# A change to a kernel

A Trainium2 kernel in raw Bass. Each change is traced through the code before it is run; then its result is given, and at the end why.

## The inputs

From the reference program:

~~~python
D_MODEL = 1024
BATCH = 1
SEQ = 256
DEPTH = 2
DEC_BATCH = 8
DEC_SEQ = 1
PAST_LEN = 2048
PAGE_SIZE = 128
MIX_WIDTH = D_MODEL
HG_WIDTH = 3 * D_MODEL // 8
HG_DK = 64
HG_DV = 64
HG_HEADS = HG_WIDTH // HG_DV
RET_WIDTH = 3 * D_MODEL // 8
RET_DV = 64
RET_HEADS = RET_WIDTH // RET_DV
RET_DK = RET_DV // 2
RET_QK = RET_HEADS * RET_DK
S5_WIDTH = MIX_WIDTH - HG_WIDTH - RET_WIDTH
S5_GROUP = 16
S5_GROUPS = S5_WIDTH // S5_GROUP
S5_STATE = 64
D_FF = 4 * D_MODEL
IN_WIDTH = 4 * HG_WIDTH + 2 * RET_QK + 2 * RET_WIDTH + S5_WIDTH
CHUNK = 16
ROPE_BASE = 10000.0
EPS = 1e-5
ALPHA = (2.0 * DEPTH) ** 0.25
BETA = (8.0 * DEPTH) ** -0.25
kernel_name = "hymba_hgrn2_retnet_s5_deepnorm_step"
~~~

The reference program's inputs, by name, type and shape:

~~~text
x_prompt: float32 [1, 256, 1024]
x_sample: float32 [8, 1, 1024]
state_hgrn: float32 [2, 8, 6, 64, 64]
state_ret: float32 [2, 8, 6, 32, 64]
state_s5_re: float32 [2, 8, 16, 64]
state_s5_im: float32 [2, 8, 16, 64]
w_in: float32 [2, 1024, 2944]
hgrn_lb_logits: float32 [2, 384]
hgrn_norm_w: float32 [2, 64]
ret_norm_w: float32 [2, 384]
s5_log_dt: float32 [2, 16]
s5_a_re: float32 [2, 16, 64]
s5_a_im: float32 [2, 16, 64]
s5_b_re: float32 [2, 16, 64, 16]
s5_b_im: float32 [2, 16, 64, 16]
s5_c_re: float32 [2, 16, 16, 64]
s5_c_im: float32 [2, 16, 16, 64]
s5_d: float32 [2, 256]
s5_glu_w: float32 [2, 256, 256]
s5_glu_b: float32 [2, 256]
w_out: float32 [2, 1024, 1024]
ln1_w: float32 [2, 1024]
ln1_b: float32 [2, 1024]
w_up: float32 [2, 1024, 4096]
w_down: float32 [2, 4096, 1024]
ln2_w: float32 [2, 1024]
ln2_b: float32 [2, 1024]
~~~

## The kernel

This version passes the check below. Parts that the changes do not touch are left out, as marked.

~~~python
from contextlib import ExitStack
import numpy as np
import concourse.bass as bass
from concourse import mybir
ALU = mybir.AluOpType
ACT = mybir.ActivationFunctionType
F32 = mybir.dt.float32
F32R = mybir.dt.float32r
U8 = mybir.dt.uint8
DEPTH = 2
D_MODEL = 1024
SEQ = 256
NSAMP = 8
PAST_LEN = 2048
T = SEQ + NSAMP
KT = D_MODEL // 128
HEADS = 6
DV = 64
HG_FT = HEADS * DV // 128
# ... lines 20 to 26 left out
S5_CHUNKS = SEQ // S5_STEP
# ... lines 28 to 52 left out
    return DOWN_A + KT + FF_HALF + (c - DOWN_B) // 2
N_TILES = tile_index(N_CHUNKS - 1) + 1
PV = {}
_at = 0
for _name, _n in (("log_dt", 8), ("a_re", 8), ("a_im", 8), ("d", 2), ("glu_b", 2), ("hg_norm", 1), ("ret_norm", 3),
                  ("ln1_w", 8), ("ln1_b", 8), ("ln2_w", 8), ("ln2_b", 8), ("logits", 3)):
# ... lines 59 to 68 stand in the diff
MATS = 512 + 512 + 512 + 512
PLAN = [{c: [] for c in range(N_CHUNKS)} for _ in range(DEPTH)]
def _plan(step, *names, layers=range(DEPTH)):
    for layer in layers:
        PLAN[layer][step] += names
# ... lines 74 to 83 left out
_plan(10, *[("s5_tab_in", 0, _t) for _t in range(4)], layers=(0,))
_plan(11, *[("s5_tab_near", 0, _h) for _h in range(2)], layers=(0,))
for _l in range(DEPTH):
    _plan(S5_FROM[_l], ("s5_sel",), layers=(_l,))
    _plan(S5_FROM[_l] + 1, ("s5_in", 0), layers=(_l,))
    _plan(S5_FROM[_l] + 2, ("s5_in", 1), layers=(_l,))
    _plan((14, 5)[_l], ("s5_in_sample",), layers=(_l,))
for _l in range(DEPTH):
    _s = LATER[_l]
    _plan(FIRST_LEVEL[_l] - 1, ("hg_first", 0), ("hg_first", 1), layers=(_l,))
    _plan(FIRST_LEVEL[_l], ("hg_first", 2), layers=(_l,))
    for _r in range(1, 7):
        _plan(8 + _s + _r, *[("hg_level", _r, _h) for _h in range(2)], layers=(_l,))
    _plan(11, ("tr_hi", 0), ("tr_hi", 1), ("tr_hi_sample",), ("tr_hk_sample",), layers=(_l,))
    _plan((14, 5)[_l], ("s5_out", 0), layers=(_l,))
    _plan((15, 6)[_l], ("s5_out", 1), layers=(_l,))
    _plan((15, 7)[_l], ("s5_out_sample",), layers=(_l,))
    for _f in range(3):
        _plan(13 + _s + _f, ("hg_kv", _f), layers=(_l,))
    _plan((18, 10)[_l], ("glu", 0), ("glu", 1), layers=(_l,))
    _plan(15 + _s, ("hg_far", 0), ("hg_far", 1), layers=(_l,))
    _plan(16, ("tr_rk", 0), ("tr_rk", 1), ("ret_score", 0), ("ret_score", 1), layers=(_l,))
    _plan(16 + _s, ("tr_hkd", 0), ("tr_hkd", 1), layers=(_l,))
    _plan(17 + _s, *[("hg_o_sample", _f) for _f in range(3)], layers=(_l,))
# ... lines 108 to 114 stand in the diff
_plan(22, ("ret_mu", 0), ("ret_mu", 1), ("ret_mu", 2))
_plan(22, ("hg_rs", 0), ("hg_rs", 1), ("hg_rs", 2), layers=(0,))
_plan(OUT0, ("ret_var",), ("ret_rs", 0), ("ret_rs", 1), ("ret_rs", 2))
_plan(DOWN_B + 5, ("ln2_shift", 0), ("ln2_shift", 1))
SUMMED = KT - 2
_plan(DOWN_B + 13, ("ln2_mu", "sum"))
_plan(N_CHUNKS - 1, ("ln2_mu", KT - 2), ("ln2_sq", "sum"), ("ln2_sq", KT - 2), ("ln2_mu", KT - 1), ("ln2_sq", KT - 1))
_plan(OUT0 + 2, ("ln1_shift", 0))
_plan(OUT0 + 3, ("ln1_shift", 1))
_plan(OUT0 + 6, ("ln1_sq", 0), ("ln1_sq", 1), ("ln1_mu", 2), ("ln1_sq", 2))
_plan(OUT0 + 7, ("ln1_mu", 3), ("ln1_sq", 3))
BEHIND_SEVEN = 4
_plan(UP_A, *[(_n, _k) for _k in range(4, KT) for _n in ("ln1_mu", "ln1_sq")])
# ... lines 128 to 136 stand in the diff
            **{"ln2_" + _n: lambda u: [u[:1]] if u[1] == "sum" else [] for _n in ("mu", "sq")},
            "hg_first": lambda u: [("hg_level", 0, h) for h in range(2)] if u[1] == 0 else []}
UNIT_ORDER = [(_l, u) for _l in range(DEPTH) for c in range(N_CHUNKS) for u in PLAN[_l][c] for u in UNITS_OF.get(u[0], lambda u: [u])(u)]
UNIT_AT = {u: n for n, u in enumerate(UNIT_ORDER)}
BY_ROW_TILE = ("hg_level", "hg_far", "ret_score")
UNITS_DONE = {}
for _at in UNIT_ORDER:
    if _at[1][0] not in BY_ROW_TILE:
        UNITS_DONE[_at] = len(UNITS_DONE) + 1
MIX_BANKS = 4
UNSPLIT = (tuple(_c for _c in range(OUT0 + 2) if _c != RG + 1), tuple(range(12, OUT0 + 2)))
# ... lines 148 to 154 stand in the diff
    with ExitStack() as ctx:
        def sb(name, shape, dt=F32):
            return ctx.enter_context(nc.sbuf_tensor(name, shape, dt))
        def sem(name):
            return ctx.enter_context(nc.semaphore(name))
        w_raw = sb("w_raw", [128, RAW_SLOTS, CHUNK])
        w_high = sb("w_high", [128, SPLIT_SLOTS, CHUNK], F32R)
        w_low = sb("w_low", [128, SPLIT_SLOTS, CHUNK], F32R)
        a_high = sb("a_high", [128, KT, T], F32R)
        a_low = sb("a_low", [128, KT, T], F32R)
        X1 = sb("X1", [128, KT, T])
        MIX = sb("MIX", [128, KT, T])
        rot = sb("rot", [128, 2, S5_TILES, S5_CHUNKS])
        mag_step = sb("mag_step", [128, S5_TILES, S5_CHUNKS])
        s5_near = sb("s5_near", [128, S5_TILES, 128])
        consts = sb("consts", [128, N_CV])
        masks = sb("masks", [128, PACKED_LEVELS, BLOCK], U8)
        vecs = sb("vecs", [128, DEPTH, N_PV])
        mats = sb("mats", [128, MATS])
        s5x0 = sb("s5x0", [128, DEPTH, 2, S5_TILES, NSAMP])
        Cs = sb("Cs", [128, S5_TILES, 32])
        s5xs = sb("s5xs", [128, 2, S5_TILES, NSAMP])
        s5fin = sb("s5fin", [128, 2, S5_TILES])
        par = sb("par", [128, 20, DEPTH, S5_TILES])
        low = sb("low", [128, 8, HG_FT])
        st_p = sb("st_p", [128, 5, DV])
        S_hg = sb("S_hg", [128, HG_FT, NSAMP, DV])
        S_rt = sb("S_rt", [128, 2, NSAMP, DV])
# ... lines 183 to 189 stand in the diff
                def msb(name, shape, dt=F32):
                    return mixers.enter_context(nc.sbuf_tensor(name, shape, dt))
                scratch = msb("scratch", [128, 8448])
                Kg = msb("Kg", [128, HG_FT, T])
                Qg = msb("Qg", [128, HG_FT, T])
# ... lines 195 to 210 left out
        def flat(a, b):
            return scratch[:, a:b]
# ... lines 213 to 220 left out
        P1, P2, P3 = flat(0, 512), flat(512, 1024), flat(1024, 1536)
        U_step = flat(1536, 2048).rearrange("p (q s k) -> p q s k", q=4, s=2)
        s5_end = flat(2048, 3072).rearrange("p (r j k) -> p r j k", r=2, j=S5_TILES)
        s5tmp = flat(0, 256).rearrange("p (i r j t) -> p i r j t", i=2, r=2, j=S5_TILES)
        U_wide = flat(8192, 8256).rearrange("p (h q t) -> p h q t", h=2, q=4)
        kt_hg = flat(0, 768).rearrange("p (a b) -> p a b", a=2)
        far = flat(768, 1536).rearrange("p (a b c) -> p a b c", a=2, b=3)
        kt_rt = flat(3072, 3584).rearrange("p (a b) -> p a b", a=2)
        qs_rt = flat(2048, 3072).rearrange("p (a b v) -> p a b v", a=2, b=NSAMP)
        qdec = [flat(3072 + 1536 * i, 3840 + 1536 * i).rearrange("p (a b) -> p a b", a=3) for i in range(2)]
        kdec = [flat(3840 + 1536 * i, 4608 + 1536 * i).rearrange("p (a b) -> p a b", a=3) for i in range(2)]
# ... lines 232 to 237 stand in the diff
        Gg = X1[:, 3:6, :].rearrange("p a b -> p (a b)")[:, 0:3 * SEQ].rearrange("p (a b) -> p a b", a=3)
        Vf, Y = MIX[:, 0:6, :], MIX[:, 6:8, :]
        sq0 = flat(KT * T, KT * T + T)
        sq_r = flat(KT * T + T, KT * T + 2 * T)
        ln1_shift, ln1_d, ln1_rs = (late[:, 4874 + T * i:4874 + T * i + T] for i in range(3))
        pre_high = [pre_a[:, k, :] for k in range(KT)]
        pre_low = [pre_a[:, KT, :], pre_a[:, KT + 1, :]] + [pre_x[:, WIDE * i:WIDE * i + WIDE] for i in range(KT - 2)]
        sq = flat(0, KT * T).rearrange("p (a b) -> p a b", a=KT)
        def cv(name):
            a, n = CV[name]
            return consts[:, a:a + n]
# ... lines 249 to 254 left out
        ident = cv("ident")
        decay = cv("decay").rearrange("p (h t) -> p h t", h=HEADS)
        k_decay = cv("k_decay").rearrange("p (a b) -> p a b", a=2)
# ... lines 258 to 263 left out
        s5_pow_in = (by_power(flat(6144, 8192)), by_power(MIX[:, :, :].rearrange("p a b -> p (a b)")[:, 0:2048]))
        tab_tmp = (flat(0, 1536), V_tok[:, :, :, :].rearrange("p a b c -> p (a b c)"))
        turns = (flat(6144, 8192), MIX[:, :, :].rearrange("p a b -> p (a b)")[:, 0:2048])
# ... lines 267 to 279 left out
        unit_done = sem("unit_done")
# ... lines 281 to 304 left out
        hrs_ready = sem("hrs_ready")
        rrs_ready = sem("rrs_ready")
# ... lines 307 to 381 left out
        def wait_unit(eng, l, name):
# ... lines 383 to 389 left out
            else:
                eng.wait_ge(unit_done, UNITS_DONE[l, name])
        def bank(l, name):
            return mix_bank[unit_index(l, name) % MIX_BANKS]
# ... lines 394 to 509 left out
        def _(pe):
            def unit(l, name):
                g = unit_index(l, name)
                need(pe, unit_free[g % MIX_BANKS], g // MIX_BANKS)
                return mix_bank[g % MIX_BANKS]
            def s5_tab_in(l, u):
# ... lines 516 to 522 left out
                mm.then_inc(unit_done, 1)
            def s5_tab_near(l, u):
# ... lines 525 to 534 left out
                mm.then_inc(unit_done, 1)
            def s5_sel(l, u):
# ... lines 537 to 542 left out
                mm.then_inc(unit_done, 1)
            def s5_in(l, u):
# ... lines 545 to 549 left out
                for jj in range(4):
                    for r in range(2):
                        at = 256 * r + 64 * jj
                        mm = pe.matmul(b[:, at:at + 64], tab_in[:, 4 * h + jj, r, :], U_step[:, jj, h, :], start=True, stop=True)
                mm.then_inc(unit_done, 1)
            def s5_in_sample(l, u):
# ... lines 556 to 558 left out
                for r in range(2):
                    for h in range(2):
                        at = 64 * r + 32 * h
                        mm = pe.matmul(b[:, at:at + 32], B_s5[:, h, r, :], U_wide[:, h, :, :].rearrange("p q t -> p (q t)"), start=True, stop=True)
                mm.then_inc(unit_done, 1)
            def s5_out(l, u):
# ... lines 565 to 567 left out
                for s in (u[1],):
                    for t in range(S5_STEP):
# ... lines 570 to 572 left out
                        for r in range(2):
                            for q in range(4):
                                o = y5_bank[32 * q:32 * q + 32, s, 64 * t + 1:64 * t + 64]
                                mm = pe.matmul(o, tab_out[:, r, 4 * s + q, t + 1, :], s5_end[:, r, 4 * s + q, 0:63], start=False, stop=(r == 1),
                                               tile_position=(0, 32 * q))
                if u[1]:
                    mm.then_inc(y5_done, 1)
            def s5_out_sample(l, u):
# ... lines 581 to 587 left out
                mm.then_inc(unit_done, 1)
            def transposes(l, u, src, rows, cols):
# ... lines 590 to 592 left out
                mm.then_inc(unit_done, 1)
# ... lines 594 to 617 left out
            def hg_first(l, u):
# ... lines 619 to 626 left out
                for t in range(2):
                    for i in range(4):
                        block = slice(128 * t + BLOCK * i, 128 * t + BLOCK * i + BLOCK)
                        for h in range(2):
                            rows = slice(64 * h, 64 * h + 64)
# ... lines 632 to 638 left out
            def hg_level(l, u):
# ... lines 640 to 646 left out
                for f in range(3):
                    for t in range(2):
                        for i in range(4 if r < PACKED_LEVELS else 2 if r == 5 else 1):
# ... lines 650 to 652 left out
                            for h in range(2):
                                rows = slice(64 * h, 64 * h + 64)
# ... lines 655 to 669 left out
            def hg_state(l, u):
                pe.wait_ge(kt_ready, 2 * l + 2)
                b = unit(l, u)
                for ft in range(3):
                    for t in range(2):
                        for h in (2 * ft, 2 * ft + 1):
                            mm = pe.matmul(b[64 * (h % 2):64 * (h % 2) + 64, 64 * ft:64 * ft + 64], kt_hg[:, t, 64 * h:64 * h + 64],
                                           V_tok[:, t, 0, 64 * h:64 * h + 64], start=(t == 0), stop=(t == 1), tile_position=(0, 64 * (h % 2)))
                mm.then_inc(unit_done, 1)
            def hg_kv(l, u):
# ... lines 680 to 682 left out
                b = unit(l, u)
                for h in range(2):
                    mm = pe.matmul(b[64 * h:64 * h + 64, :].rearrange("p (b v) -> p b v", b=8), ks_tok[:, 128 * ft + 64 * h:128 * ft + 64 * h + 64],
                                   v_own[V_OWN[ft]][:, :, 64 * h:64 * h + 64], start=True, stop=True, tile_position=(0, 64 * h))
                mm.then_inc(unit_done, 1)
            def ret_kv(l, u):
                i = u[1]
                pe.wait_ge(ks_ready, 2 * l + 2)
                b = unit(l, u)
                for h in range(4 * i, min(4 * i + 4, HEADS)):
                    pe.wait_ge(vown_ready, 6 * l + 3 + h // 2 + 1)
                    o = b[32 * (h % 4):32 * (h % 4) + 32, :].rearrange("p (b v) -> p b v", b=8)
                    mm = pe.matmul(o, kr_tok[:, 32 * h:32 * h + 32], v_own[V_OWN[3 + h // 2]][:, :, 64 * (h % 2):64 * (h % 2) + 64],
                                   start=True, stop=True, tile_position=(0, 32 * (h % 4)))
                    if h in (3, 5):
                        mm.then_inc(unit_done, 1)
            def hg_o(l, u):
# ... lines 700 to 704 left out
                b = unit(l, u)
                halves = [(h, b[64 * h:64 * h + 64, :], slice(128 * ft + 64 * h, 128 * ft + 64 * h + 64)) for h in range(2)]
                for h, o, hc in halves:
                    pe.matmul(o[:, 0:128], V_tok[:, 0, 0, hc], near[:, h, ft, 0, :], start=True, stop=True, tile_position=(0, 64 * h))
                for h, o, hc in halves:
                    pe.matmul(o[:, 128:256], V_tok[:, 0, 0, hc], far[:, h, ft, :], start=True, stop=False, tile_position=(0, 64 * h))
                for h, o, hc in halves:
                    mm = pe.matmul(o[:, 128:256], V_tok[:, 1, 0, hc], near[:, h, ft, 1, :], start=False, stop=True, tile_position=(0, 64 * h))
                mm.then_inc(unit_done, 1)
            def hg_o_sample(l, u):
                pe.wait_ge(qshg_ready, l + 1)
                name, ft = u
# ... lines 717 to 723 stand in the diff
                pe.wait_ge(qsrt_ready, l + 1)
                name, i = u
                b = bank(l, (name,)) if i else unit(l, (name,))
                for bp in range(NSAMP // 2):
                    at = 16 * i + 4 * bp
                    mm = pe.matmul(b[:, at:at + 4], qs_rt[:, i, 2 * bp:2 * bp + 2, :].rearrange("p b v -> p (b v)"), cv("quad_sum"), start=True, stop=True)
                if i:
                    mm.then_inc(unit_done, 1)
            def ret_score(l, u):
# ... lines 733 to 735 left out
                pair = [(h, unit(l, ("ret_score", h))) for h in (u[1], u[1] + 1)]
                for h, b in pair:
                    q, i = 32 * (h % 4), h // 4
                    pe.matmul(b[:, 0:256], KR[q:q + 32, i, 0:128], QR[q:q + 32, i, 0:256], start=True, stop=True, tile_position=(q, 0))
                for h, b in pair:
                    q, i = 32 * (h % 4), h // 4
                    pe.matmul(b[:, 256:384], KR[q:q + 32, i, 128:256], QR[q:q + 32, i, 128:256], start=True, stop=True,
                              tile_position=(q, 0)).then_inc(score_done[h % 2], 1)
            def ret_state(l, u):
                pe.wait_ge(ktr_ready, 2 * l + 2)
                pe.wait_ge(vtok_ready, 4 * l + 4)
                b = unit(l, u)
                for heads in ((0, 1, 2, 3), (4, 5)):
                    for t in range(2):
                        for h in heads:
                            q, i = 32 * (h % 4), h // 4
                            mm = pe.matmul(b[q:q + 32, 64 * i:64 * i + 64], kt_rt[:, t, 32 * h:32 * h + 32], V_tok[:, t, 1, 64 * h:64 * h + 64],
                                           start=(t == 0), stop=(t == 1), tile_position=(0, q))
                mm.then_inc(unit_done, 1)
            def ret_o(l, u):
# ... lines 756 to 758 left out
                b = unit(l, u)
                halves = [(h, 64 * (h % 2), b[64 * (h % 2):64 * (h % 2) + 64, :], slice(64 * h, 64 * h + 64)) for h in (2 * ft, 2 * ft + 1)]
                for h, at, o, hc in halves:
                    pe.matmul(o[:, 0:128], V_tok[:, 0, 1, hc], RS[:, h, 0:128], start=True, stop=True, tile_position=(0, at))
                for h, at, o, hc in halves:
                    pe.matmul(o[:, 128:256], V_tok[:, 0, 1, hc], RS[:, h, 128:256], start=True, stop=False, tile_position=(0, at))
                for h, at, o, hc in halves:
                    mm = pe.matmul(o[:, 128:256], V_tok[:, 1, 1, hc], RS[:, h, 256:384], start=False, stop=True, tile_position=(0, at))
                mm.then_inc(unit_done, 1)
            def glu(l, u):
                pe.wait_ge(gelu_done, l + 1)
                b = unit(l, u)
                for k in range(2):
                    mm = pe.matmul(b[:, 0:T], glu_w[:, k, 128 * u[1]:128 * u[1] + 128], Y[:, k, :], start=(k == 0), stop=(k == 1))
                mm.then_inc(unit_done, 1)
# ... lines 774 to 809 stand in the diff
                b = unit(l, (name,)) if k == first else bank(l, (name,))
                pe.wait_ge(ready, n)
                mm = pe.matmul(b[:, 0:T], cv("model_mean"), src[:, k, :], start=(k == first), stop=(k == last))
                if k == last:
                    mm.then_inc(unit_done, 1)
            def ln1_shift_(l, u):
# ... lines 816 to 822 left out
            def summed_mean(l, u, sum_ready, tile_sum, ready, src):
                name, k = u
                if k == "sum":
                    b = unit(l, (name,))
                    pe.wait_ge(sum_ready, l + 1)
                    pe.matmul(b[:, 0:T], cv("model_mean"), tile_sum, start=True, stop=False)
                    return
                pe.wait_ge(ready, 8 * l + k + 1)
                mm = pe.matmul(bank(l, (name,))[:, 0:T], cv("model_mean"), src[:, k, :], start=False, stop=(k == KT - 1))
                if k == KT - 1:
                    mm.then_inc(unit_done, 1)
# ... lines 834 to 837 left out
            units = dict(s5_tab_in=s5_tab_in, s5_tab_near=s5_tab_near, s5_sel=s5_sel, s5_in=s5_in, s5_in_sample=s5_in_sample, s5_out=s5_out, s5_out_sample=s5_out_sample, tr_hi=tr_hi, tr_hi_sample=tr_hi_sample,
                         tr_rv=tr_rv, tr_rv_sample=tr_rv_sample, tr_hk_sample=tr_hk_sample, tr_rk_sample=tr_rk_sample, tr_rk=tr_rk, tr_hkd=tr_hkd,
                         hg_first=hg_first, hg_level=hg_level, hg_far=hg_far, hg_state=hg_state, hg_kv=hg_kv, ret_kv=ret_kv, hg_o=hg_o, hg_o_sample=hg_o_sample,
                         ret_o_sample=ret_o_sample, ret_score=ret_score, ret_state=ret_state, ret_o=ret_o, glu=glu, hg_ms=hg_ms, ret_mu=ret_mu,
# ... lines 842 to 929 left out
        def _(act):
            def tile(l, c):
                return dense_tile(act, l, c)
# ... lines 933 to 935 left out
            def copied(s, n, freed):
                act.wait_ge(s, n)
                act.sem_inc(freed, 1)
# ... lines 939 to 953 left out
            def table_copies(l, lx, part):
# ... lines 955 to 959 left out
                else:
                    for h in range(2):
                        b, fu = got(l, ("s5_tab_near", lx, h))
                        bv = b[:, :].rearrange("p (j n) -> p j n", j=4)
                        for i in range(S5_STEP):
                            rows = slice(32 * i, 32 * i + 32)
                            act.activation(s5_near[rows, 4 * h:4 * h + 4, 32 * i:128], bv[rows, :, 32 * i:128], ACT.Copy).then_inc(tab_ready, 1)
                        copied(tab_ready, 12 * lx + 4 * h + 8, fu)
            def near_top(l, r):
                n = 32 if r == 5 else 64
                for h in range(2):
                    b, fu = got(l, ("hg_level", r, h))
                    bv = b[:, 0:6 * n].rearrange("p (f t c) -> p f t c", f=HG_FT, t=2)
                    for at in (0, 64) if r == 5 else (0,):
                        act.activation(near[at:at + n, h, :, :, at + n:at + 2 * n], bv[at:at + n, :, :, :], ACT.Copy).then_inc(near_top_ready, 1)
                    copied(near_top_ready, 10 * l + (2 * h + 2 if r == 5 else 9 + h), fu)
            def near_unpack(l):
                act.wait_ge(near_ready, 10 * l + 10)
                for i in range(4):
                    rows = slice(BLOCK * i, BLOCK * i + BLOCK)
                    act.activation(near[rows, :, :, :, BLOCK * i:BLOCK * i + BLOCK],
                                   near_packed[rows, :, :, :].rearrange("p h (f t) c -> p h f t c", t=2), ACT.Copy).then_inc(near_top_ready, 1)
# ... lines 982 to 984 left out
            def mixer_work(l, c):
                if HF < c <= HF + 3:
# ... lines 987 to 990 left out
                    act.activation(sig_n[:, i, :], p, ACT.Sigmoid, scale=-1.0).then_inc(sig_ready, 1)
                    copied(sig_ready, 6 * l + 2 * i + 2, fr)
                    act.wait_ge(bounds_ready, 1)
                    act.activation(Fg[:, i, :], sig_f[:, i, 0:SEQ], ACT.Identity, scale=one_lb, bias=lb).then_inc(gate_ready, 1)
                    act.activation(Fs[:, i, :], sig_f[:, i, SEQ:T], ACT.Identity, scale=one_lb, bias=lb).then_inc(gate_ready, 1)
                    act.activation(Kg[:, i, :], sig_n[:, i, :], ACT.Copy, scale=one_lb).then_inc(gate_ready, 1)
# ... lines 997 to 1014 left out
                elif c == RQ + 2:
                    p, fr = tile(l, RQ + 1)
                    act.activation(QR[0:64, 1, :], p[0:64], ACT.Copy).then_inc(rqk_ready, 1)
                    act.activation(KR[0:64, 1, :], p[64:128], ACT.Copy, scale=RET_DK ** -0.5).then_inc(rqk_ready, 1)
                    copied(rqk_ready, 4 * l + 3, fr)
                elif c == RQ + 3:
                    p, fr = tile(l, RQ + 2)
                    act.activation(KR[:, 0, :], p, ACT.Copy, scale=RET_DK ** -0.5).then_inc(rqk_ready, 1)
# ... lines 1023 to 1065 left out
                if c == (17, 9)[l]:
                    act.wait_ge(gelarg_ready, l + 1)
                    act.activation(gel, gel, ACT.Sigmoid, scale=GELU_C1).then_inc(gel_ready, 1)
                if c == (19, 11)[l]:
                    for m in range(2):
                        b, fu = got(l, ("glu", m))
                        act.activation(gel[:, m, :], b[:, 0:T], ACT.Sigmoid, bias=pv(l, "glu_b")[:, m:m + 1]).then_inc(gel_ready, 1)
# ... lines 1073 to 1083 left out
                if c == 18 + s:
# ... lines 1085 to 1091 left out
                    for ft in range(3):
                        b, fu = got(l, ("hg_o", ft))
                        act.activation(MIX[:, ft, 0:SEQ], b[:, 0:SEQ], ACT.Copy).then_inc(ohg_copied, 1)
                        copied(ohg_copied, 7 * l + 4 + ft + 1, fu)
                        act.activation(head_sq[:, ft, :], MIX[:, ft, :], ACT.Square).then_inc(hsq_ready, 1)
# ... lines 1097 to 1101 left out
                    copied(stp_ready, 3 * l + 1, fu)
                if c == 19:
                    b, fu = got(l, ("tr_rv_sample",))
                    act.activation(vs_tok[:, 1, :], b[0:NSAMP, 0:384], ACT.Copy).then_inc(vs_ready, 1)
                    copied(vs_ready, 2 * l + 2, fu)
                    b, fu = got(l, ("tr_rk_sample",))
                    act.activation(kr_tok, b[0:NSAMP, 0:256], ACT.Copy).then_inc(ks_ready, 1)
                    copied(ks_ready, 2 * l + 2, fu)
                    for t in range(2):
                        b, fu = got(l, ("tr_rv", t))
                        act.activation(V_tok[:, t, 1, :], b[:, 0:384], ACT.Copy).then_inc(vtok_ready, 1)
                        copied(vtok_ready, 4 * l + 2 + t + 1, fu)
                if c == 21:
                    for ft in range(3):
                        b, fu = got(l, ("ret_o", ft))
                        act.activation(MIX[:, 3 + ft, 0:SEQ], b[:, 0:SEQ], ACT.Copy).then_inc(ort_copied, 1)
                        copied(ort_copied, 11 * l + ft + 1, fu)
# ... lines 1119 to 1121 left out
                    copied(stp_ready, 3 * l + 3, fu)
                if c == 22:
                    b, fu = got(l, ("ret_o_sample",))
# ... lines 1125 to 1131 left out
                    copied(ort_copied, 11 * l + 11, fu)
                if c == 20 + s:
                    head_root(l, ("hg_ms",), 0, hsd_ready)
                if c == 23:
                    for ft in range(3):
                        act.wait_ge(orc_ready, 3 * l + ft + 1)
# ... lines 1138 to 1146 stand in the diff
            def mixer_end(l):
                act.wait_ge(chunk_done, l * N_CHUNKS + N_IN)
                for i in (0, 1, 2):
                    split_a(l, i, hmix_ready, 3 * l + i + 1)
                for i in (6, 7):
# ... lines 1152 to 1156 left out
            def ln1_columns(l):
                at, _ = PV["ln1_w"]
                act.activation(pre_a[:, 0:KT, T:WIDE].rearrange("p k j -> p j k"), vecs[:, l, at:at + 2 * KT].rearrange("p (j k) -> p j k", j=2), ACT.Copy).then_inc(columns_ready, 1)
            def ln1_scaled(l, m):
                act.wait_ge(xc_ready, 8 * l + m + 1)
                act.activation(pre_high[m][:, 0:T], X1[:, m, :], ACT.Copy, scale=pv(l, "ln1_w")[:, m:m + 1]).then_inc(prehigh_ready, 1)
            def ln1_square(l, m):
                act.activation(sq[:, m, :], X1[:, m, :], ACT.Square).then_inc(xsq_ready, 1)
            def ln1_mean(l):
# ... lines 1166 to 1168 left out
                copied(mean_ready, 2 * l + 2, fu)
            def ln1_deviation(l):
                act.wait_ge(var_ready, l + 1)
                act.activation(sq0, sq_r, ACT.Sqrt, bias=cv("eps")).then_inc(deviation_ready, 1)
            def ln1_step(l, c):
                if c == OUT0 + 4:
                    b, fu = got(l, ("ln1_shift",))
                    act.activation(ln1_shift, b[:, 0:T], ACT.Copy, scale=float(KT / 2)).then_inc(shift_ready, 1)
                    copied(shift_ready, l + 1, fu)
                    ln1_columns(l)
                for at, tiles in ((OUT0 + 5, (0, 1, 2)), (OUT0 + 6, (3, 4)), (OUT0 + 7, (5, 6)), (OUT0 + 7, (7,))):
                    if c == at:
# ... lines 1181 to 1186 left out
            def ln1_output(l, m):
                act.wait_ge(xn_ready, 8 * l + m + 1)
                act.activation(X1[:, m, :], X1[:, m, :], ACT.Identity, bias=pv(l, "ln1_b")[:, m:m + 1]).then_inc(x1_ready, 1)
# ... lines 1190 to 1194 left out
            def ln2_step(l, c):
                k = c - DOWN_B
                if k == 6:
                    b, fu = got(l, ("ln2_shift",))
                    act.activation(ln1_shift, b[:, 0:T], ACT.Copy, scale=float(KT / 2)).then_inc(shift2_ready, 1)
# ... lines 1200 to 1205 left out
            def norm(l):
# ... lines 1207 to 1212 left out
                act.activation(sq0, sq_r, ACT.Sqrt, bias=cv("eps")).then_inc(deviation2_ready, 1)
                for m in range(KT):
                    act.wait_ge(scaled2_ready, 8 * l + m + 1)
                    to, done = (a_high, ahigh_ready) if l + 1 < DEPTH else (X, y_ready)
                    act.activation(to[:, m, :], X[:, m, :], ACT.Identity, bias=pv(l, "ln2_b")[:, m:m + 1]).then_inc(done, 1)
            def ln2_output(l, m):
                act.wait_ge(a_ready, 24 * (l + 1) + m + 1)
                act.activation(X[:, m, :], X[:, m, :], ACT.Identity, bias=pv(l, "ln2_b")[:, m:m + 1]).then_inc(x2_ready, 1)
# ... lines 1221 to 1224 left out
            def linear_hidden(l, m):
                n = 16 * l + m
                act.wait_ge(linear_ready, n + 1)
                act.activation(relu[:, m % 2, :], relu[:, m % 2, :], ACT.Relu, scale=-1.0, bias=row_sums[:, m % 2, 1:2]).then_inc(linear_relu, 1)
# ... lines 1229 to 1302 left out
        def _(dve):
            last = {"sem": None, "n": 0}
            count = {}
            def put(ins, s=None):
                s = dve_step if s is None else s
                count[s.name] = count.get(s.name, 0) + 1
                ins.then_inc(s, 1)
                last["sem"], last["n"] = s, count[s.name]
# ... lines 1311 to 1321 left out
            def tile(l, c):
                return dense_tile(dve, l, c)
            tt, ts, stt, cp = dve.tensor_tensor, dve.tensor_scalar, dve.scalar_tensor_tensor, dve.tensor_copy
# ... lines 1325 to 1380 left out
            def s5_tables(l):
# ... lines 1382 to 1414 left out
                both, one = [128, 2, 8, 32], [128, 8, 32]
# ... lines 1416 to 1454 left out
            def s5_half(l, h):
# ... lines 1456 to 1468 left out
                for r in range(2):
                    at = slice(256 * r, 256 * r + 256)
# ... lines 1471 to 1567 left out
            def rotary(l, X_):
# ... lines 1569 to 1571 left out
                put(tt(X_[:, :, :], X_[:, :, :], cv("cos").unsqueeze(1).broadcast_to([128, 2, T]), ALU.mult))
                chain(tt(sw, sw, cv("sin").unsqueeze(1).broadcast_to([128, 2, T]), ALU.mult))
# ... lines 1574 to 1580 left out
            def hgrn_sample_decay(l):
                dve.wait_ge(states_loaded, 32 * (l + 1))
                S = S_hg[:, :, :, :].rearrange("p a b v -> p (a b) v")
                put(tt(S, S, Fs[:, :, :].rearrange("p a b -> p (a b)").unsqueeze(2).broadcast_to([128, 24, DV]), ALU.mult))
# ... lines 1585 to 1590 left out
            def hgrn_sample_q(l):
                settle()
                for ft in range(3):
                    put(tt(qs_hg[:, ft, :, :], S_hg[:, ft, :, :], Qg[:, ft, SEQ:T].unsqueeze(2).broadcast_to([128, NSAMP, DV]), ALU.mult),
                        qshg_ready if ft == 2 else None)
            def ret_sample_add(l, i):
# ... lines 1597 to 1599 left out
                put(stt(S, S, cv("gamma")[0:n, i:i + 1], b[0:n, :], ALU.mult, ALU.add), srt_ready)
                free(fu)
            def ret_sample_q(l):
                settle()
                for i in range(2):
                    put(tt(qs_rt[:, i, :, :], S_rt[:, i, :, :], QR[:, i, SEQ:T].unsqueeze(2).broadcast_to([128, NSAMP, DV]), ALU.mult),
                        qsrt_ready if i == 1 else None)
            def ret_scores(l, h):
                b, fu = got(l, ("ret_score", h))
                put(tt(RS[:, h, 0:256], b[:, 0:256], decay[:, h, :], ALU.mult))
                put(tt(RS[:, h, 256:384], b[:, 256:384], decay[:, h, 0:128], ALU.mult), rs_ready)
                free(fu)
            def ret_k_decay(l, t):
                b, fu = got(l, ("tr_rk", t))
# ... lines 1614 to 1622 stand in the diff
                    b, fu = got(l, (name, ft))
                    put(tt(MIX[:, 3 * w + ft, :], MIX[:, 3 * w + ft, :], b[:, 0:T], ALU.mult), ready)
                    free(fu)
            def mixer_work(l, c):
                if c in (S5_FROM[l] + 2, S5_FROM[l] + 3):
# ... lines 1628 to 1719 left out
            def columns_low(l, ks):
                at, _ = PV["ln1_w"]
# ... lines 1722 to 1913 left out
def _pack_weights(w_in, w_out, w_up, w_down):
    a = 384
    seg = {"hq": 0, "hf": a, "hi": 2 * a, "hg": 3 * a, "rq": 4 * a, "rk": 4 * a + 192, "rv": 4 * a + 384, "rg": 5 * a + 384, "su": 6 * a + 384}
    def cut(name, n, at=0):
        return w_in[:, :, seg[name] + at:seg[name] + at + n]
# ... lines 1919 to 1926 left out
    return np.ascontiguousarray(np.concatenate(out, axis=1))
def _columns(x, tiles):
    return x.reshape(DEPTH, tiles, 128).transpose(2, 0, 1)
def _constants():
    c = np.zeros((128, N_CV), np.float32)
    def put(name, value):
        a, n = CV[name]
        c[:, a:a + n] = value
    put("ident", np.eye(128))
    put("head_mean", np.kron(np.eye(2), np.ones((64, 64))) / 64)
# ... lines 1937 to 1944 left out
    log_gamma = np.log1p(-np.exp2(-5.0 - np.arange(HEADS))).astype(np.float32).astype(np.float64)
    s, t = np.arange(128)[:, None], np.arange(256)[None, :]
    dec = np.where(t >= s, np.exp(log_gamma[:, None, None] * np.maximum(t - s, 0)), 0.0)
    put("decay", dec.transpose(1, 0, 2).reshape(128, -1))
    left = 255 - np.arange(256)
    kd = np.zeros((2, 128, 256))
    kd[:, :, :192] = np.exp(left[:, None] * np.repeat(log_gamma, RET_DK)[None, :]).reshape(2, 128, 192)
    put("k_decay", kd.transpose(1, 0, 2).reshape(128, 512))
    g = np.zeros((128, 2))
    g[:, 0] = np.repeat(np.exp(log_gamma[:4]), 32)
    g[:64, 1] = np.repeat(np.exp(log_gamma[4:]), 32)
# ... lines 1956 to 1962 stand in the diff
    masks[:, 0, :] = (s >> 1 == t >> 1) & (s <= t)
    for L in range(1, PACKED_LEVELS):
        masks[:, L, :] = (s >> (L + 1) == t >> (L + 1)) & ((s >> L) & 1 == 0) & ((t >> L) & 1 == 1)
    return c, masks
def kernel(**inputs):
# ... lines 1968 to 1976 left out
    def put(name, value):
        at, n = PV[name]
        vec[:, :, at:at + n] = value
# ... lines 1980 to 1994 left out
    for g in range(16):
        s, j, o = g // 8, g // 2, g % 2
        for r, n in enumerate(("re", "im")):
# ... lines 1998 to 2006 left out
    arrays["state_hg"] = np.ascontiguousarray(a["state_hgrn"].reshape(DEPTH, NSAMP, 3, 128, DV).transpose(0, 3, 2, 1, 4))
# ... lines 2008 to 2027 left out
    return tuple(np.ascontiguousarray(v) for v in (
        y[:SEQ].reshape(1, SEQ, D_MODEL), y[SEQ:].reshape(NSAMP, 1, D_MODEL),
        hg_p, rt_p, s5_p[0], s5_p[1], hg_s, rt_s, s5_s[0], s5_s[1]))
~~~

## The check

Each version is built for the chip and then run in the instruction-level simulator with its race detector on. The run must end, and the outputs must be finite and agree with the reference within bounds. A version can fail by a data race, a semaphore race, a deadlock, NaN or inf, wrong values, a read of memory that it has not written, or a refusal by the build. The simulator fills memory that was never written with NaN and refuses most reads of bytes that still belong to an earlier tile.

## Change 1, to the kernel above

~~~diff
--- before.py
+++ after.py
@@ -59,10 +59,11 @@
     PV[_name] = (_at, _n)
     _at += _n
 N_PV = _at
+BLOCK = 32
 CV = {}
 _at = 0
 for _name, _n in (("ident", 128), ("head_mean", 128), ("model_mean", 128), ("cos", T), ("sin", T),
-                  ("decay", HEADS * 256), ("k_decay", 512), ("gamma", 2), ("eps", 1), ("pair_sum", 2), ("quad_sum", 4), ("steps", S5_CHUNKS)):
+                  ("decay", HEADS * 256), ("k_decay", 512), ("gamma", 2), ("eps", 1), ("pair_sum", BLOCK), ("quad_sum", 4), ("steps", S5_CHUNKS)):
     CV[_name] = (_at, _n)
     _at += _n
 N_CV = _at
@@ -108,7 +109,7 @@
     _plan(17, ("ret_score", 2), ("ret_score", 3), layers=(_l,))
     _plan(17 + _s, ("hg_o", 0), ("hg_o", 1), ("hg_o", 2), ("hg_state",), layers=(_l,))
     _plan(18, ("tr_rv_sample",), ("tr_rk_sample",), ("tr_rv", 0), ("tr_rv", 1), ("ret_score", 4), ("ret_score", 5), layers=(_l,))
-    _plan((22, 19)[_l], *[("hg_ms", _t) for _t in range(3)], layers=(_l,))
+    _plan((22, 19)[_l], ("hg_ms",), layers=(_l,))
 _plan(20, ("ret_kv", 0), ("ret_kv", 1), ("ret_o", 0), ("ret_o", 1), ("ret_o", 2), ("ret_state",))
 _plan(21, ("ret_o_sample", 0), ("ret_o_sample", 1))
 _plan(21, ("hg_rs", 0), ("hg_rs", 1), ("hg_rs", 2), layers=(1,))
@@ -128,9 +129,9 @@
 for _l in range(DEPTH - 1):
     _plan(TABLES_AT, *[("s5_tab_in", _l + 1, _t) for _t in range(4)], layers=(_l,))
     _plan(TABLES_AT + 1, *[("s5_tab_near", _l + 1, _h) for _h in range(2)], layers=(_l,))
-STOPS = ({19: (3, 6), 21: (4,), 22: (3, 6)}, {17: (3, 6), 19: (3, 6), 21: (4,)})
+STOPS = ({19: (3, 6), 21: (4,), 22: (2,)}, {17: (3, 6), 21: (4,)})
 UNITS_OF = {"s5_out": lambda u: [],
-            **{_n: lambda u: [u[:1]] if u[1] == 0 else [] for _n in ("hg_o_sample", "ret_o_sample", "hg_ms")},
+            **{_n: lambda u: [u[:1]] if u[1] == 0 else [] for _n in ("hg_o_sample", "ret_o_sample")},
             **{_n + "_shift": lambda u: [u[:1]] if u[1] == 0 else [] for _n in ("ln1", "ln2")},
             "ln1_mu": lambda u: [u[:1]] if u[1] == 2 else [],
             "ln1_sq": lambda u: [u[:1]] if u[1] == 0 else [],
@@ -148,7 +149,6 @@
 SPLIT = [_n % N_CHUNKS not in UNSPLIT[_n // N_CHUNKS] for _n in range(DEPTH * N_CHUNKS)]
 FIRST_SPLIT = [min(_c for _c in range(N_CHUNKS) if _c not in UNSPLIT[_l]) for _l in range(DEPTH)]
 BY_POOL = 3
-BLOCK = 32
 PACKED_LEVELS = 5
 def build(nc, xT, weights, vectors, matrices, constants, level_masks, state_hg, state_rt, state_s5,
           y_out, hg_p_out, rt_p_out, s5_p_out, hg_s_out, rt_s_out, s5_s_out):
@@ -183,7 +183,6 @@
         near = sb("near", [128, 2, HG_FT, 2, 128])
         near_packed = sb("near_packed", [128, 2, 2 * HG_FT, BLOCK])
         V_tok = sb("V_tok", [128, 2, 2, 384])
-        head_sd = sb("head_sd", [128, 2, 3, HEADS])
         with ExitStack() as residual_stream:
             X = residual_stream.enter_context(nc.sbuf_tensor("X", [128, KT, T], F32))
             with ExitStack() as mixers:
@@ -232,6 +231,7 @@
         level_space = flat(3072, 6144)
         qs_hg = flat(1536, 3072).rearrange("p (a b v) -> p a b v", a=3, b=NSAMP)
         RS = flat(6144, 8448).rearrange("p (a b) -> p a b", a=HEADS)
+        head_sd = flat(0, 2 * T).rearrange("p (a b) -> p a b", a=2)
         head_sq = flat(4608, 4608 + 6 * T).rearrange("p (a b) -> p a b", a=6)
         swapped = X1[:, 0:2, :]
         sig_f, sig_n, gel = X1[:, 0:3, :], X1[:, 3:6, :], X1[:, 6:8, :]
@@ -717,7 +717,7 @@
                 b = bank(l, (name,)) if ft else unit(l, (name,))
                 for bp in range(NSAMP // 2):
                     at = 2 * (4 * ft + bp)
-                    mm = pe.matmul(b[:, at:at + 2], qs_hg[:, ft, 2 * bp:2 * bp + 2, :].rearrange("p b v -> p (b v)"), cv("pair_sum"), start=True, stop=True)
+                    mm = pe.matmul(b[:, at:at + 2], qs_hg[:, ft, 2 * bp:2 * bp + 2, :].rearrange("p b v -> p (b v)"), cv("pair_sum")[:, 0:2], start=True, stop=True)
                 if ft == 2:
                     mm.then_inc(unit_done, 1)
             def ret_o_sample(l, u):
@@ -774,36 +774,35 @@
             def head_mean(l, u, src):
                 b = unit(l, u)
                 pe.matmul(b[:, 0:T], cv("head_mean"), src, start=True, stop=True).then_inc(unit_done, 1)
-            def head_power(b, w, ts):
-                for t in ts:
-                    n = (128, 128, NSAMP)[t]
-                    for ft in range(3):
-                        mm = pe.matmul(b[0:n, 6 * t + 2 * ft:6 * t + 2 * ft + 2], head_sq[:, 3 * w + ft, 128 * t:128 * t + n], cv("pair_sum"), start=True, stop=True)
-                if ts[-1] == 2:
-                    mm.then_inc(unit_done, 1)
+            def head_power(l, u, w):
+                b = unit(l, u)
+                for ft in range(3):
+                    rows = slice(BLOCK * ft, BLOCK * ft + BLOCK)
+                    mm = pe.matmul(b[rows, 0:T], cv("pair_sum"), head_sq[:, 3 * w + ft, :],
+                                   start=True, stop=True, tile_position=(0, BLOCK * ft))
+                mm.then_inc(unit_done, 1)
             def head_spread(l, u, w):
+                ft = u[1]
                 b = unit(l, u)
-                for t, n in enumerate((128, 128, NSAMP)):
-                    for h in range(2):
-                        one = 2 * u[1] + h
-                        mm = pe.matmul(b[64 * h:64 * h + 64, 128 * t:128 * t + n], head_sd[0:n, w, t, one:one + 1].broadcast_to([n, 64]), ident[0:n, 0:n],
-                                       start=True, stop=True, tile_position=(0, 64 * h))
+                rows = slice(BLOCK * ft, BLOCK * ft + BLOCK)
+                for h in range(2):
+                    pick = ident[rows, BLOCK * ft + h:BLOCK * ft + h + 1].broadcast_to([BLOCK, DV])
+                    mm = pe.matmul(b[DV * h:DV * h + DV, 0:T], pick, head_sd[rows, w, :], start=True, stop=True, tile_position=(BLOCK * ft, DV * h))
                 mm.then_inc(unit_done, 1)
             def hg_ms(l, u):
                 pe.wait_ge(hsq_ready, 3 * l + 3)
-                name, t = u
-                head_power(bank(l, (name,)) if t else unit(l, (name,)), 0, (t,))
+                head_power(l, u, 0)
             def hg_rs(l, u):
-                pe.wait_ge(hrs_ready, 2 * l + 2)
+                pe.wait_ge(hrs_ready, l + 1)
                 head_spread(l, u, 0)
             def ret_mu(l, u):
                 pe.wait_ge(ort_copied, 11 * l + 11)
                 head_mean(l, u, MIX[:, 3 + u[1], :])
             def ret_var(l, u):
                 pe.wait_ge(rsq_ready, 3 * l + 3)
-                head_power(unit(l, u), 1, range(3))
+                head_power(l, u, 1)
             def ret_rs(l, u):
-                pe.wait_ge(rrs_ready, 2 * l + 2)
+                pe.wait_ge(rrs_ready, l + 1)
                 head_spread(l, u, 1)
             def partial_mean(l, u, ready, n, src, first, last):
                 name, k = u
@@ -1138,9 +1137,8 @@
                         act.activation(head_sq[:, 3 + ft, :], MIX[:, 3 + ft, :], ACT.Square).then_inc(rsq_ready, 1)
             def head_root(l, name, w, ready):
                 b, fu = got(l, name)
-                act.activation(head_sd[:, w, 0:2, :], b[:, 0:12].rearrange("p (t h) -> p t h", t=2), ACT.Sqrt, scale=1.0 / 64, bias=cv("eps")).then_inc(ready, 1)
-                act.activation(head_sd[0:NSAMP, w, 2, :], b[0:NSAMP, 12:18], ACT.Sqrt, scale=1.0 / 64, bias=cv("eps")[0:NSAMP]).then_inc(ready, 1)
-                copied(ready, 2 * l + 2, fu)
+                act.activation(head_sd[0:96, w, :], b[0:96, 0:T], ACT.Sqrt, scale=1.0 / 64, bias=cv("eps")[0:96]).then_inc(ready, 1)
+                copied(ready, l + 1, fu)
             def split_a(l, m, ready, n):
                 act.wait_ge(ready, n)
                 act.activation(a_high[:, m, :], MIX[:, m, :], ACT.Copy).then_inc(ahigh_ready, 1)
@@ -1614,9 +1612,8 @@
                 put(tt(kt_rt[:, t, :], b[:, 0:256], k_decay[:, t, :], ALU.mult), ktr_ready)
                 free(fu)
             def head_inverse(l, w, sd, ready):
-                dve.wait_ge(sd, 2 * l + 2)
-                put(dve.reciprocal(head_sd[:, w, 0:2, :], head_sd[:, w, 0:2, :]), ready)
-                put(dve.reciprocal(head_sd[0:NSAMP, w, 2, :], head_sd[0:NSAMP, w, 2, :]), ready)
+                dve.wait_ge(sd, l + 1)
+                put(dve.reciprocal(head_sd[0:96, w, :], head_sd[0:96, w, :]), ready)
             def head_scale(l, name, w, ready):
                 settle()
                 for ft in range(3):
@@ -1956,7 +1953,7 @@
     put("gamma", g)
     put("eps", EPS)
     put("steps", S5_STEP * np.arange(S5_CHUNKS))
-    put("pair_sum", np.kron(np.eye(2), np.ones((64, 1))))
+    put("pair_sum", np.tile(np.kron(np.eye(2), np.ones((64, 1))), (1, BLOCK // 2)))
     put("quad_sum", np.kron(np.eye(4), np.ones((32, 1))))
     masks = np.zeros((128, PACKED_LEVELS, BLOCK), np.uint8)
     s, t = np.arange(128)[:, None] % BLOCK, np.arange(BLOCK)[None, :]
~~~

### Trace

1. Hunks in order.
 - `BLOCK` moves up; `pair_sum` widens from 2 to 32 columns of `consts`.
 - `hg_ms` becomes one unit at (22, 19).
 - `STOPS` is rewritten, and `hg_ms` leaves `UNITS_OF`.
 - The old `BLOCK` line and the separate `head_sd` tensor go; `head_sd` becomes `flat(0, 2 * T)` of `scratch`, [128, 2, 264].
 - `hg_o_sample` takes `pair_sum[:, 0:2]`.
 - `head_power` writes rows 32·ft of one PSUM bank. `head_spread` reads 32 rows of `ident` and `head_sd` at partition 32·ft.
 - `head_root` and `head_inverse` shrink to one instruction each. The waits on `hrs_ready`, `rrs_ready`, `sd` and `ready` change from 2l+2 to l+1.
 - `_constants` tiles `pair_sum` 16 times.

2. Constants and space. `np.tile(np.kron(np.eye(2), np.ones((64, 1))), (1, 16))` is 128×32, and column j sums the half j%2. `CV` gives 32 columns. `consts` grows by 120 bytes a partition; the removed `head_sd` held 2·3·6·4 = 144. `BLOCK` is now defined before `CV` and before `masks`. `hg_o_sample` still multiplies by the same two columns.

3. Does `head_power` give the right rows? For ft = 0, 1, 2 it writes `b[0:32]`, `b[32:64]`, `b[64:96]`, 264 fp32 columns each (1056 bytes, inside one 2 KiB bank). Row 32·ft + j holds the power of head 2·ft + j%2. All K = 128 rows are used, and the column tiles are 0, 32, 64. Each start clears written-bits only in its own quadrant, so no group damages another. One increment, on ft = 2, covers the unit.

4. Does `head_root` read anything unwritten? It reads `b[0:96, 0:T]`, exactly the three blocks, and writes `head_sd[0:96, w, :]`. `cv("eps")[0:96]` matches in partitions. The reciprocal covers the same 96 rows in place. One increment per layer gives 1 then 2, and the waits ask for l+1: 1 and 2. The old count was two per layer, with 2l+2, so no printed wait on these paths is left behind.

5. Does `head_spread` select the right row? For ft = 1, h = 1, `pick` is `ident[32:64, 33:34]` broadcast to [32, 64]; its only one is at row 33. The product puts `head_sd[33, w, :]`, head 3, on output rows 64 to 127. For ft = 2, h = 0, row 64 is head 4. Values are correct, and tile (32·ft, 64·h) matches the operands' start partitions and the output's.

6. Is `flat(0, 528)` still in use? `kt_hg` is `flat(0, 768)`, last read by `hg_state`. In the plan `hg_state` precedes `hg_ms`, and `head_root` waits by `got` for `hg_ms`. The Trainium skill states that PSUM writes of matmuls land in issue order, and both units use the full rows. So `kt_hg` is dead by the write. `far` starts at 768. `s5tmp`, `P1` and `tab_tmp[0]` share the columns but belong to S5 work; s5_out ends by chunk 15 or 7. The views in lines 213 to 220 are left out.

7. Later writer of the same columns: `sq = flat(0, KT * T)`, written by `ln1_square`. LayerNorm follows the output projection, which needs the `MIX` tiles scaled by `head_scale` from the spread banks. The reads by `hg_rs` and `ret_rs` finish first along that path.

8. Do banks or the cut `STOPS` deadlock? Under the old `UNITS_OF`, `hg_ms` counted as one unit; it still does, so bank numbering is unchanged. In layer 0, chunk 22 lists `hg_ms`, `ret_mu` 0 to 2, `hg_rs` 0 to 2. `hg_rs` 0 reuses the bank of `hg_ms`, freed by `copied(ready, l + 1, fu)`, which comes from work PE has already issued. The code that interprets `STOPS` is left out, but no printed line makes ACT wait on a later PE unit here.

9. Completion of `hg_rs`. The old matmuls all had row position 0: `tile_position=(0, 64 * h)`. The new ones have `tile_position=(BLOCK * ft, DV * h)`. Unit 0 sits on rows 0–31, unit 1 on 32–63, unit 2 on 64–95. Each ends with `mm.then_inc(unit_done, 1)`, on one shared semaphore. Can unit 1's increment come before unit 0's?

10. The kernel treats row tiles apart: `BY_ROW_TILE = ("hg_level", "hg_far", "ret_score")` are skipped when `UNITS_DONE` is numbered. `ret_score` uses `tile_position=(q, 0)` and increments `score_done[h % 2]`, one semaphore per member of a pair on different row tiles. Among the printed units, those on a nonzero row tile stay off `unit_done`. `hg_rs` and `ret_rs` are not added to that tuple, so they still get numbers n, n+1, n+2 on `unit_done`.

11. Does the chip order them? The Trainium skill reports that concurrent tiles' matmuls were seen to complete in program order in its traces. It also says that different row tiles run concurrently in the array, and for two of them writing one bank it leaves the synchronisation to software. For Tile, queue order between two TensorE instructions suffices except across row tiles. A checker holding that exception sees increments of unit 0 and unit 1 with no order between them.

12. Follow the wait. `head_scale` does `got(l, (name, ft))`; for ft = 0 that is `unit_done` ≥ n. Between the last matmuls of units 0 and 1, PE waits only on `hrs_ready`, already met, and on `unit_free` of a different bank. Neither holds unit 1 until unit 0 completes. So n could be reached by unit 1's increment, on rows 32–63, with unit 0's bank unfinished. The same holds for `ret_rs` 0 to 2 at `OUT0`. Dense matmuls between the units would order them, but that loop is left out, and one stop cannot separate all three.

13. Is there a bank conflict as well? Units 0, 1, 2 use three consecutive banks of four, and inside one unit the two matmuls share a row tile. Different row tiles never meet in one bank there.

14. Weighing: arithmetic, shapes, counts and the scratch overlay hold. The weak place is the shared `unit_done` incremented from three row tiles, against the rule kept by `BY_ROW_TILE`. The forecast is a semaphore race at `hg_rs`, first met in layer 0. The remaining chance of a pass rests on matmul completion being counted as program order.

Verdict before the run: it fails with a semaphore race (chance of passing: 33 in 100).

### Result

The version passed the check. It also gave the right result on a Trainium2 chip.

## Why change 1 passed

A near version was refused by the build:

~~~text
AssertionError: matmul: the stationary operand (lhsT) lowers to [[3033, 128], [0, 16], [1, 2]], which must be a [K, M] pattern with exactly one free dimension (got 3 dims including the partition dim); slice or rearrange lhsT so its free dims merge (the compiler back end: "RHS AP can only have one free dimension")
  line 509, in build: @block.tensor
  line 919, in _: units[u[0]](l, u)
  line 792, in hg_ms: head_power(l, u, 0)
  line 781, in head_power: mm = pe.matmul(b[rows, 0:T], cv("pair_sum").unsqueeze(1).broadcast_to([128, BLOCK // 2, 2]), head_sq[:, 3 * w + ft, :],
~~~

From that version to this one (the hunks that bear on the fault; 2 others are left out):

~~~diff
--- before.py
+++ after.py
@@ -60,8 +60,9 @@
     _at += _n
 N_PV = _at
+BLOCK = 32
 CV = {}
 _at = 0
 for _name, _n in (("ident", 128), ("head_mean", 128), ("model_mean", 128), ("cos", T), ("sin", T),
-                  ("decay", HEADS * 256), ("k_decay", 512), ("gamma", 2), ("eps", 1), ("pair_sum", 2), ("quad_sum", 4), ("steps", S5_CHUNKS)):
+                  ("decay", HEADS * 256), ("k_decay", 512), ("gamma", 2), ("eps", 1), ("pair_sum", BLOCK), ("quad_sum", 4), ("steps", S5_CHUNKS)):
     CV[_name] = (_at, _n)
     _at += _n
@@ -779,5 +779,5 @@
                 for ft in range(3):
                     rows = slice(BLOCK * ft, BLOCK * ft + BLOCK)
-                    mm = pe.matmul(b[rows, 0:T], cv("pair_sum").unsqueeze(1).broadcast_to([128, BLOCK // 2, 2]), head_sq[:, 3 * w + ft, :],
+                    mm = pe.matmul(b[rows, 0:T], cv("pair_sum"), head_sq[:, 3 * w + ft, :],
                                    start=True, stop=True, tile_position=(0, BLOCK * ft))
                 mm.then_inc(unit_done, 1)
@@ -786,6 +786,8 @@
                 b = unit(l, u)
                 rows = slice(BLOCK * ft, BLOCK * ft + BLOCK)
-                pick = ident[rows, BLOCK * ft:BLOCK * ft + 2].unsqueeze(2).broadcast_to([BLOCK, 2, DV])
-                pe.matmul(b[:, 0:T], pick, head_sd[rows, w, :], start=True, stop=True, tile_position=(BLOCK * ft, 0)).then_inc(unit_done, 1)
+                for h in range(2):
+                    pick = ident[rows, BLOCK * ft + h:BLOCK * ft + h + 1].broadcast_to([BLOCK, DV])
+                    mm = pe.matmul(b[DV * h:DV * h + DV, 0:T], pick, head_sd[rows, w, :], start=True, stop=True, tile_position=(BLOCK * ft, DV * h))
+                mm.then_inc(unit_done, 1)
             def hg_ms(l, u):
                 pe.wait_ge(hsq_ready, 3 * l + 3)
@@ -1952,5 +1954,5 @@
     put("eps", EPS)
     put("steps", S5_STEP * np.arange(S5_CHUNKS))
-    put("pair_sum", np.kron(np.eye(2), np.ones((64, 1))))
+    put("pair_sum", np.tile(np.kron(np.eye(2), np.ones((64, 1))), (1, BLOCK // 2)))
     put("quad_sum", np.kron(np.eye(4), np.ones((32, 1))))
     masks = np.zeros((128, PACKED_LEVELS, BLOCK), np.uint8)
~~~

The change could most easily have broken at the stationary operands of `head_power` and `head_spread`. Each has to repeat a small pattern out to 32 or 64 columns. The deciding rule is in the message: lhsT must be a [K, M] pattern with exactly one free dimension.

The near version built the 32 columns inside the access pattern with `cv("pair_sum").unsqueeze(1).broadcast_to([128, BLOCK // 2, 2])`. It lowered to `[[3033, 128], [0, 16], [1, 2]]`: a step of 0 and then a step of 1, which cannot merge.

This version stores the repetition instead. `("pair_sum", BLOCK)` and `np.tile(..., (1, BLOCK // 2))` put 32 real columns in `consts`, so `cv("pair_sum")` has one free run. The near `pick`, broadcast to `[BLOCK, 2, DV]`, had steps 1 and 0 and broke the same rule; the build stopped before it, so that refusal is not run. Here the loop over `h` broadcasts one column to `[BLOCK, DV]`, a single free dimension with step 0.

The sums remain right: row 32·ft + j holds head 2·ft + j%2, and `pick` takes rows 32·ft + h.

The trace in hindsight. The facts listed in steps 9 and 10 hold; steps 11, 12 and 14 went wrong. They took `tile_position=(BLOCK * ft, DV * h)` with `mm.then_inc(unit_done, 1)` as unordered increments. Step 11 had the contrary rule in hand: the Trainium skill's TensorE page says matmuls are monotone in start and end, and that one increment on the last tile's matmul is sound. It was set aside for an exception about two row tiles writing one bank, which step 13 itself shows is absent. `BY_ROW_TILE` was read as a ban on `unit_done` for every nonzero row tile, without a line saying so. The run reported no race; whether the detector uses queue order or intervening work is not shown.

Steps 3 and 5 checked values, rows and tile positions, but never counted the free dimensions of lhsT. The printed slice `cv("pair_sum")` and `broadcast_to([BLOCK, DV])` each give one, which closes the place where the near version failed. The counts in steps 2 and 4 hold. Step 6 left `P2`, `flat(512, 1024)`, off its list: it shares columns 512 to 527 with `head_sd`, and its uses are not printed.

To carry over. When a matmul's stationary operand is widened by repetition, count its free dimensions after merging: a repeated single column is one, a repeated pair is two and is refused. For increments from different row tiles into different banks, apply the TensorE page's completion order before forecasting a semaphore race.
